# A change to a kernel

A Trainium2 kernel in raw Bass. Each change is traced through the code before it is run; then its result is given, and at the end why.

## The inputs

From the reference program:

~~~python
D_MODEL = 1024
BATCH = 1
SEQ = 256
DEPTH = 2
N_A_LAYERS = DEPTH // 2
N_B_LAYERS = DEPTH - N_A_LAYERS
PLE_DIM = 256
DN_ALPHA = (2.0 * DEPTH) ** 0.25
DN_BETA = (8.0 * DEPTH) ** -0.25
NORM_EPS = 1e-5
ML_HEADS = 8
ML_QK_DIM = D_MODEL // (2 * ML_HEADS)
ML_V_DIM = D_MODEL // ML_HEADS
ML_CHUNK = 64
ML_Q_END = ML_HEADS * ML_QK_DIM
ML_K_END = 2 * ML_HEADS * ML_QK_DIM
ML_V_END = ML_K_END + ML_HEADS * ML_V_DIM
ML_I_END = ML_V_END + ML_HEADS
ML_F_END = ML_I_END + ML_HEADS
ML_IN_COLS = ML_F_END + D_MODEL
MLA_HEADS = 8
MLA_NOPE_DIM = 128
MLA_ROPE_DIM = 64
MLA_V_DIM = 128
MLA_KV_RANK = 256
MLA_Q_RANK = 384
ROPE_THETA = 10000.0
ATTN_BLOCK = 128
PEER_HEADS = 8
PEER_N_KEYS = 128
PEER_N_EXPERTS = PEER_N_KEYS * PEER_N_KEYS
PEER_KEY_DIM = 256
PEER_HALF = PEER_KEY_DIM // 2
PEER_TOPK = 16
PEER_BLOCK = 128
DEPTH_2 = 1
HEAD_DIM = 64
NSA_HEADS = 8
NSA_KV_GROUPS = 2
NSA_REP = NSA_HEADS // NSA_KV_GROUPS
SB_HEADS = 8
CMP_BLOCK = 32
CMP_STRIDE = 16
def setup_inputs(seed=0):
    out = dict(first_inputs(seed))
    for name, value in second_inputs(seed + 1).items():
        if name != "x":
            out[name + "_2"] = value
    return out
def setup_inputs(seed=0):
    import zlib
    import numpy as np
    out = dict(_drawn_inputs(seed))
    spreads = {}
    factors = {'a_hn_g': 3.9,
     'kv_norm_g': 7.589,
     'b_q_norm_g': 8.0,
     'cmp_pos_k_2': 194.782,
     'cmp_pos_v_2': 24.387}
    for name, (base, spread) in spreads.items():
        noise = np.random.default_rng([zlib.crc32(name.encode()), seed]).standard_normal(out[name].shape)
        drawn = base * np.exp(spread * noise) if base else spread * noise
        out[name] = __import__('jax').numpy.asarray(drawn.astype(out[name].dtype))
    for name, factor in factors.items():
        out[name] = (out[name] * factor).astype(out[name].dtype)
    return out
~~~

## The kernel

This version passes the check below. Parts that the changes do not touch are left out, as marked.

~~~python
import math
from contextlib import ExitStack
import numpy as np
import concourse.bass as bass
from concourse import mybir
F32 = mybir.dt.float32
U32 = mybir.dt.uint32
I32 = mybir.dt.int32
ALU = mybir.AluOpType
ACT = mybir.ActivationFunctionType
AX = mybir.AxisListType.X
P = 128
D = 1024
T = 256
TB = T // P
# ... lines 16 to 37 left out
UNIT_BASE = tuple(sum(len(u) for u in UNIT_HEADS[:r]) for r in range(WINDOWS + 1))
UNITS = len(PAIRED)
CHOICES = UNIT_BASE[WINDOWS]
HD = 64
NCMP, CW = 15, 16
FF = 2816
FC = FF // P
SCALE = 1.0 / math.sqrt(HD)
SLOPES = [2.0 ** (-8.0 * (i + 1) / H) for i in range(H)]
FAR = 1e33
NEG = -1e30
ADA_COLS = (0, 1, 2, 3, 6, 7, 8, 9, 4, 5)
ADA_POOL = ADA_COLS[7:]
ADA_GATES = (10, 11)
SLOT = 4096
NW = 4
X_MIX, X_PEER, X_PLE = 1, 2, 3
X_LAYER = 3
X_HYBRID = DEPTH * X_LAYER + 1
SUM_SLOTS = ("sum", "move", "turn", "stats", "sqrt", "apply")
PLE_SLOTS = ("turn x", "move x", "gate 0a", "gate 0b", "gate 1a", "gate 1b", "product", "add")
MLA_SLOTS = ("turn x", "move x", "ckv", "cq a", "cq b", "kr", "rms", "rms sqrt", "rms scale", "turn c", "move c", "kn",
             "kvv", "q 0", "q 1", "move q", "rope")
NA = 4
ATT_SLOTS = NA + 7
OUT_SLOTS = ("out 0a", "out 0b", "out 1a", "out 1b", "add", "sqrt", "apply")
USTEPS = 5
CHOOSE_FROM = 5
PQ_SLOTS = CHOOSE_FROM + USTEPS * UNITS + 2
FIRST_UNITS = UNIT_BASE[2] - 1
FIRST_SLOTS = USTEPS * FIRST_UNITS + 6
RMS_SLOTS = ("rms", "rms sqrt", "rms apply")
NEXT_SLOTS = len(SUM_SLOTS) + len(PLE_SLOTS) + len(MLA_SLOTS) + ATT_SLOTS + len(OUT_SLOTS) + 2 + PQ_SLOTS
HYBRID = (dict(nsa=(9, 11, 13, 15), sb=(17, 22), ya=26, yb=30, n=33, pair=1),
          dict(nsa=tuple(range(9, 17)), sb=tuple(range(17, 21)), ya=26, yb=28, n=31, pair=2))
MIX_SLOTS = ("out 0a", "out 0b", "out 1a", "out 1b", "add", "sqrt", "apply", "turn", "move")
FGROUPS = tuple(tuple(range(c, min(c + 4, FC))) for c in range(0, FC, 4))
FFN_SLOTS = sum(2 * -(-len(g) // 2) for g in FGROUPS) + 2
DOWN_FIRST = 3
LAST_SLOTS = len(SUM_SLOTS) + len(PLE_SLOTS) + len(RMS_SLOTS) + HYBRID[0]["n"] + len(MIX_SLOTS) + FFN_SLOTS
NSA_HEADS = (((0, 1, 2, 3), (4, 5, 6, 7)), ((0, 2), (5, 7), (4, 6), (1, 3)))
# ... lines 79 to 85 stand in the diff
    done = 0
    for k in range(GROUPS):
        if k == 0:
            for _ in range(lead):
                next(slots)
                done += 1
        head(k)
        upto = min(n, lead + -(-(k + 1) * (n - lead) // over))
        while done < upto:
            next(slots)
            done += 1
        tail(k)
    assert done == n and next(slots, None) is None, (window, done, n)
def weave_parts(window, slots, head, tail):
    n, lead, over = PLAN[window]
    done = 0
    for k in range(GROUPS):
        if k == 0:
            for _ in range(lead):
                while next(slots) is None:
                    pass
                done += 1
        head(k)
        upto = min(n, lead + -(-(k + 1) * (n - lead) // over))
        first = True
        while done < upto:
            if next(slots) is not None:
                done += 1
            if first:
                tail(k)
                first = False
        if first:
            tail(k)
    assert done == n and next(slots, None) is None, (window, done, n)
def build(nc, a, out, dbg=None):
    with ExitStack() as ctx:
        program(nc, a, out, ctx, dbg or {})
def program(nc, a, out, ctx, dbg):
    def sb(name, shape, dt=F32):
        return ctx.enter_context(nc.sbuf_tensor(name, shape, dt))
    sems = {}
# ... lines 127 to 135 left out
    yt = sb("y_tok", [P, TB, D])
# ... lines 137 to 213 left out
    ada_part_in = [yt[:, i, :].rearrange("p (k n) -> p k n", k=2) for i in range(2)]
# ... lines 215 to 225 left out
    for tb in range(TB):
        c = carve(yt[:, 1 - tb, :])
# ... lines 228 to 246 left out
    N = dict(cb=c(TB, H, CW), cdist=c(TB, CW), dist=c(T), maskS=c(T), keep=c(T), vcm=c(H, HD), hid=c(2, CW),
             hidv=c(2, 4, CW), kc=c(2, CW), ga=c(24), w2=c(3, HD), m8=c(8), rv=c(2), cE=c(H, CW), cPT=c(P),
             cmx=c(H), csm=c(H), crc=c(H), mod=c(4, KC), bada=c(4, KC), ng=c(2, KC), gs=c(2, KC), posc=c(2, 16),
             kcv=c(4, T))
# ... lines 251 to 261 left out
    N.update(g1=zs[:, 0:D], g2=zs[:, D:2 * D])
    free_x = xT[:, :, P:T]
    b0.update(E=[free_x[:, 0:4, :], free_x[:, 4:8, :]], z=[zt[0]], t=[zt[1]], lk=[zt[2]], z1=[zt[3]])
    c = carve(yt[:, 1, :])
# ... lines 266 to 278 left out
    def _(pe):
# ... lines 280 to 311 left out
        def ada_load(j):
            i = nw[0]
            nw[0] += 1
            rec = dict(kind="w", src=rows(a["w_ada_2"][0], j * 512, 512), slot=i % NW, i=i, kc=KC, n=512, p=P, done=None)
            loads.append(rec)
            ada_order.append(j)
            ada_at[j] = (i % NW, 16 * (i // NW + 1), rec)
        def ada_sum(j):
            slot, _, rec = ada_at[j]
            pe.wait_ge(sem("ada_part"), ada_order.index(j) + 1)
            o = open_(f"ada{j}")
            close(mm(o[:, :], ones[:, :], ring[:, slot, (KC - 1) * 512:KC * 512]), f"ada{j}")
            last_use(rec, f"ada{j}")
        def aux(dst, src, key, after=None):
# ... lines 326 to 380 left out
        for nm, c0 in (("q", 0), ("k", H * QK)):
            w, rec = take(rows(win, c0, 512), KC, 512)
            for j in ADA_COLS[0:1] if nm == "q" else ADA_COLS[1:3]:
                ada_load(j)
            for ch in range(4):
                featT(f"{nm}{ch}", w, xT, slice(ch * P, (ch + 1) * P), KC)
                if nm == "k" and ch == 1:
                    ada_sum(ADA_COLS[0])
# ... lines 389 to 391 left out
        for tb in range(TB):
# ... lines 393 to 401 left out
        ada_sum(ADA_COLS[1])
        for half in range(2):
            w, rec = take(rows(win, A_V + half * 512, 512), KC, 512)
            for j in ADA_COLS[3:5] if half == 0 else ADA_COLS[5:6]:
                ada_load(j)
            for tb in range(TB):
                tok(f"v_{tb}_{half}", xT, w, cols(tb), 512, KC)
                if half == 0:
                    ada_sum(ADA_COLS[2 + tb])
            last_use(rec, f"v_1_{half}")
        ada_sum(ADA_COLS[4])
# ... lines 413 to 429 left out
        for tb in range(TB):
# ... lines 431 to 434 left out
        for h in range(H):
# ... lines 436 to 438 left out
            if h in (1, 2):
# ... lines 440 to 442 left out
                if half == 1:
                    ada_load(ADA_COLS[6])
            if h == 0:
                ada_sum(ADA_COLS[5])
# ... lines 447 to 450 left out
        for tb in range(TB):
            transposes("hT", hv, KC, tb, sem("h_ready"), tb + 1)
        for tb in range(TB):
# ... lines 454 to 456 left out
        def out0(tb, half, ks=range(KC)):
# ... lines 458 to 462 left out
        ada_sum(ADA_COLS[6])
# ... lines 464 to 526 left out
        def no_head(k):
            pass
        def sum_slots(l, tb):
# ... lines 530 to 540 left out
            for half in range(2):
                nm = f"pt{l}_{tb}_{half}"
                o = open_(nm)
                for k in range(4):
                    ins = nc.tensor.transpose(o[:, k * P:(k + 1) * P],
                                              yt[:, tb, half * 512 + k * P:half * 512 + (k + 1) * P], ident[:, :])
# ... lines 547 to 549 left out
            yield "sqrt"
# ... lines 551 to 570 left out
        def mla_slots(tb):
# ... lines 572 to 593 left out
            yield "rms sqrt"
            yield "rms scale"
            pe.wait_ge(sem("c_ready"), tb + 1)
            for nm, c0, n in ((f"ckvT_{tb}", 0, 2), (f"cqT_{tb}", KV_RANK, 3)):
                o = open_(nm)
                for k in range(n):
                    ins = nc.tensor.transpose(o[:, k * P:(k + 1) * P], yt[:, tb, c0 + k * P:c0 + (k + 1) * P],
# ... lines 601 to 685 left out
        def out_slots(tb):
# ... lines 687 to 697 left out
            yield "sqrt"
# ... lines 699 to 743 left out
            if half == 0 and part == 0:
                pe.wait_ge(sem("yT"), 2 * tb + 2)
            w, rec = key_w["out"]
            nm = f"mix2_{tb}_{half}"
            tok(nm, B[tb]["yT"], w, slice(0, P), 512, KC, ks=range(4 * part, 4 * part + 4))
            if part == 1:
                last_use(rec, nm)
        def gate_spread():
            for half in range(2):
                nm = f"g1_{half}"
                o = open_(nm)
                for c in range(4):
                    k = half * 4 + c
                    ins = mm(o[:, c * P:(c + 1) * P], adac[:, 4, k:k + 1].broadcast_to([P, P]), ident[:, :])
                close(ins, nm)
        def mix_slots():
            for half in range(2):
                for part in range(2):
                    out_piece(0, half, part)
                    if (half, part) == (0, 0):
                        b, k = place["bO_0"]
                        aux(N["g1"], a["bg1"], "hyb_gates", (bank_full[b], k + 1))
                        pe.wait_ge(sem("columns"), 1)
                        gate_spread()
                    yield f"out {half}{'ab'[part]}"
            yield "add"
            yield "sqrt"
            yield "apply"
            transposes("xT7", yt, KC, 0, xn_ready[0], 2)
            yield "turn"
            yield "move"
        def ffn_slots(tb):
            await_T("xT7", tb)
            for g, chs in enumerate(FGROUPS):
                n = len(chs) * P
                for nm, w_dram in ((f"fg{tb}_{g}", a["w_ffn_gate_2"][0]), (f"fu{tb}_{g}", a["w_ffn_up_2"][0])):
                    w, rec = take(rows(w_dram, chs[0] * P, n), KC, n)
                    o = open_(nm)
                    for e in range(len(chs)):
                        ins = feat(o, e * P, w, xT, slice(e * P, (e + 1) * P), range(KC), KC, cols(tb))
                        if e % 2 == 1:
# ... lines 785 to 790 stand in the diff
        down_n = [0]
        down_w = {}
        def down(tb, name, g, half, first, last):
            nm = f"{name}_{half}"
            chs = FGROUPS[g]
            if half == 0:
                pe.wait_ge(sem(f"hid{tb}"), g + 1)
                down_w[0] = take(a["w_ffn_down_2"][0][chs[0] * P:(chs[-1] + 1) * P, :].rearrange("(k p) n -> p k n", p=P),
                                 len(chs), D)
            w, rec = down_w[0]
            o = open_(nm) if g == first else bank(nm)
            held.add(place[nm][0])
            for k in range(len(chs)):
                ins = mm(o[:, :], B[tb]["hid"][:, chs[k], :], w[:, k, half * 512:half * 512 + 512],
                         g == first and k == 0, g == last and k == len(chs) - 1)
            if g == last:
                close(ins, nm)
                held.discard(place[nm][0])
                if half == 1:
                    last_use(rec, nm)
            elif half == 1:
                down_n[0] += 1
                ins.then_inc(sem("down_used"), 1)
                rec["done"] = (sem("down_used"), down_n[0])
        def down_first():
            for g in range(DOWN_FIRST):
                for half in range(2):
                    down(0, "dnA", g, half, 0, DOWN_FIRST - 1)
                    yield
        def hybrid_slots(tb):
            plan, X = HYBRID[tb], B[tb]
            w_in = a["w_in_2r"]
            n = (tb + 1) * P
            nsa_heads, sb_heads = NSA_HEADS[tb], SB_HEADS[tb]
            ng = len(nsa_heads)
            pend = {}
            touched = set()
            def rows_of(h):
                return slice((h % 2) * HD, (h % 2) * HD + HD)
            def key_rows(h):
                return slice(h // 4 * HD, h // 4 * HD + HD)
# ... lines 832 to 957 left out
                w, rec = pend["mg"]
                for e in (2 * part, 2 * part + 1):
                    ins = feat(bank(nm), e * P, w, xT, slice(e * P, (e + 1) * P), range(KC), KC, cols(tb))
                if part == 1:
                    close(ins, nm)
                    last_use(rec, nm)
            def merge(nm, w_dram, src, half):
                if half == 0:
                    pend[nm] = take(rows(w_dram, 0, D), 4, D)
                w, rec = pend[nm]
                name = f"{nm}_{tb}_{half}"
                o = open_(name)
                for e in range(4):
                    ins = feat(o, e * P, w, src, slice((half * 4 + e) * P, (half * 4 + e + 1) * P), range(4), 4,
                               slice(0, P))
                close(ins, name)
                if half == 1:
                    last_use(rec, name)
            def compress():
                nm = f"cp_{tb}"
                o = open_(nm)
                ck = X["ckin"].rearrange("p v l g n -> p (v l g n)")
                for kv in range(2):
                    w, rec = take(a[f"cmp_w1_{'kv'[kv]}_2"][0].rearrange("(l p) m -> p l m", p=P), 16, P)
                    if kv == 0:
                        pe.wait_ge(sem("ckin_ready"), 2 * tb + 2)
                    for l in range(16):
                        q = l % 4
                        c0 = (kv * 16 + (l - 1 if q == 3 else l)) * 16
                        ins = mm(o[32 * q:32 * q + 32, kv * P:(kv + 1) * P], ck[:, c0:c0 + 32], w[:, l, :],
                                 kv == 0 and l < 4, kv == 1 and l >= 12)
                    if kv == 0:
                        ins.then_inc(sem("cmp_used"), 1)
                        rec["done"] = (sem("cmp_used"), tb + 1)
                close(ins, nm)
                last_use(rec, nm)
            def gather_compressed():
                moved(pe, f"cp_{tb}")
                for kv in range(2):
                    nm = f"ch{kv}_{tb}"
# ... lines 998 to 1007 stand in the diff
                for g, s in enumerate(plan["sb"]):
                    if i == s + 3:
                        bL(g)
                for gs in paired(plan["nsa"], 0, False):
                    nS(gs)
                for gs in paired(plan["sb"], 0, False):
                    bS(gs)
                if i == 19:
                    cO()
                for gs in paired(plan["nsa"], 6, True):
                    nO(gs)
                for gs in paired(plan["sb"], 6, True):
                    bO(gs)
                if i == 0:
                    transposes("xT6", yt, KC, tb, xn_ready[tb], 1)
                if i == 2:
                    await_T("xT6", tb)
                for nm, c0, s in (("cmp", 512, 2), ("nq", 0, 4), ("kk", 1024, 6), ("bq", 1816, 12), ("bk", 2328, 14)):
                    if i in (s, s + 1):
                        proj(nm, c0, i - s)
                if i == 7:
                    compress()
                if i == 9:
                    gather_compressed()
                if i == 10:
                    w, rec = take(rows(w_in, 1536, 280), KC, 280)
                    tok(f"vv_{tb}", xT, w, cols(tb), 280, KC)
                    last_use(rec, f"vv_{tb}")
                if i == 11:
                    moved(pe, f"ch0_{tb}")
                    moved(pe, f"ch1_{tb}")
                    nm = f"kc_{tb}"
                    o = open_(nm)
                    close(mm(o[:, 0:2 * CW], N["w2"][:, 0:2, :].rearrange("p a b -> p (a b)"),
                             N["hid"].rearrange("p g n -> p (g n)")), nm)
                    nm = f"vc_{tb}"
                    o = open_(nm)
                    close(mm(o[:, 0:HD], N["hidv"].rearrange("p g r n -> p (g r n)"), N["w2"][:, 2, :]), nm)
                if i == 13:
                    moved(pe, f"kc_{tb}")
                    for e in range(2):
                        open_(f"cS{e}_{tb}")
                    for x in range(4):
                        for e in range(2):
                            nm = f"cS{e}_{tb}"
                            r = slice(e * HD, e * HD + HD)
                            ins = mm(bank(nm)[:, x * CW:(x + 1) * CW], X["qT"][r, x, :], N["kc"][r, e, :])
                            if x == 3:
                                close(ins, nm)
                if i == 16:
                    pend["bv"] = take(rows(w_in, 2840, 512), KC, 512)
                if i in (16, 17):
                    w, rec = pend["bv"]
                    tok(f"bv_{tb}", xT, w, cols(tb), 512, KC, ks=range(4 * (i - 16), 4 * (i - 16) + 4))
                    if i == 17:
                        last_use(rec, f"bv_{tb}")
                        pe.wait_ge(sem("cprobs"), tb + 1)
                        nm = f"cT_{tb}"
                        o = open_(nm)
                        close(nc.tensor.transpose(o[:, 0:P], N["cE"].rearrange("p h n -> p (h n)"), ident[:, :]), nm)
                if 18 <= i < 26:
                    mg((i - 18) // 2, i % 2)
                for half in range(2):
                    if i == plan["ya"] + half:
                        moved(pe, f"nO_{tb}")
                        merge("ya", a["w_proj_a_2"][0], X["oaT"], half)
# ... lines 1074 to 1081 stand in the diff
            yield from ple_slots(1, 0)
            yield from RMS_SLOTS
            yield from hybrid_slots(0)
            yield from mix_slots()
            yield from ffn_slots(0)
        for r, slots in enumerate((first_slots(), next_slots(0), next_slots(1), last_slots())):
            start(r)
            weave(r, slots, no_head, row_tail(r))
        fill = down_first()
        for nm in sum_slots(1, 1):
            if nm == "sum":
                next(fill)
            if nm == "turn":
                for _ in range(3):
                    next(fill)
        for nm in ple_slots(1, 1):
            if nm == "gate 1b":
                next(fill)
        aux(lnp[:, 0, :], a["nfg"], "lnp", (x_ready[1], X_LAYER + X_PEER))
        for nm in hybrid_slots(1):
            if nm == "hybrid 0":
                next(fill)
                aux(N["g2"], a["bg2"], "hyb_gates")
        for half in range(2):
            for part in range(2):
                out_piece(1, half, part)
        for g in range(DOWN_FIRST, len(FGROUPS)):
            for half in range(2):
                down(0, "dnB", g, half, DOWN_FIRST, len(FGROUPS) - 1)
        transposes("xT7", yt, KC, 1, xn_ready[1], 2)
        for _ in ffn_slots(1):
            pass
        for g in range(len(FGROUPS)):
            for half in range(2):
                down(1, "dn", g, half, 0, len(FGROUPS) - 1)
    @block.sync
    def _(sp):
        sp.dma_start(xT[:, :, :], a["xTin"].rearrange("(k p) t -> p k t", p=P)).then_inc(sem("xT_loaded"), 16)
        done_of = {}
        for r in loads:
            if r["kind"] == "w":
# ... lines 1123 to 1132 left out
        for tb in range(TB):
            sp.wait_ge(sem("out_ready"), tb + 1)
            sp.dma_start(out[tb * P:(tb + 1) * P, :], yt[:, tb, :]).then_inc(sem("out_done"), 16)
        sp.wait_ge(sem("out_done"), 16 * TB)
    @block.gpsimd
    def _(pool):
        step = Steps(pool, "pool_step")
# ... lines 1140 to 1159 left out
        for (l, i), at in SPREAD_AT.items():
# ... lines 1161 to 1247 left out
    def _(act):
        step = Steps(act, "act_step")
# ... lines 1250 to 1259 left out
        def sqrt(n):
            nsq[0] += 1
            act.wait_ge(sem("var_ready"), nsq[0])
            f(sdv[:, 0:n], var[:, 0:n], ACT.Sqrt).then_inc(sem("sd_ready"), 1)
# ... lines 1264 to 1289 left out
        sqrt(16)
# ... lines 1291 to 1294 left out
        for tb in range(TB):
            evac_T("hT", A["hT"], tb)
        sqrt(1)
# ... lines 1298 to 1326 left out
        def sum_slots(l, tb):
            yield "sum"
            act.wait_ge(sem("chosen"), UNIT_BASE[min(l * TB + tb + 2, WINDOWS)])
            for half in range(2):
                evac(f"pe{l}_{tb}_{half}", yt[:, tb, half * 512:half * 512 + 512], whole)
# ... lines 1332 to 1334 left out
            sqrt(1)
            yield "sqrt"
            yield "apply"
        def ple_slots(l, tb):
            def gate(half):
                evac(f"pg{l}_{tb}_{half}", yt[:, tb, half * 512:half * 512 + 512], whole, fn=ACT.Tanh, scale=0.5)
# ... lines 1341 to 1351 left out
        def mla_slots(tb):
# ... lines 1353 to 1355 left out
            act.dma_start(yt[:, tb, 640:1024], a["qng"]).then_inc(sem("mla_par"), 16)
            yield "move x"
            yield "ckv"
            evac(f"ckv_{tb}", yt[:, tb, 0:KV_RANK], lambda ps: ps[:, 0:KV_RANK])
            yield "cq a"
            yield "cq b"
            evac(f"cq_{tb}", yt[:, tb, KV_RANK:640], lambda ps: ps[:, 0:Q_RANK])
# ... lines 1363 to 1367 left out
            sqrt(2)
            yield "rms sqrt"
# ... lines 1370 to 1403 left out
        def out_slots(tb):
# ... lines 1405 to 1409 left out
            sqrt(1)
            yield "sqrt"
# ... lines 1412 to 1429 left out
        def first_slots():
            for i in range(FIRST_SLOTS):
# ... lines 1432 to 1435 left out
                if i == 1:
                    sqrt(1)
# ... lines 1438 to 1461 left out
        def rms_slots():
            yield "rms"
            sqrt(1)
            yield "rms sqrt"
# ... lines 1466 to 1476 left out
        def hybrid_slots(tb):
# ... lines 1478 to 1506 left out
            for i in range(plan["n"]):
# ... lines 1508 to 1577 left out
                    if i == 20 + 2 * m:
                        evac(f"mg_{tb}_{m}", X["sg"][m], split(4), fn=ACT.Tanh, scale=0.5)
                if tb == 1 and i == 2:
                    for half in range(2):
                        evac(f"dnA_{half}", yt[:, 0, half * 512:half * 512 + 512], whole)
                yield f"hybrid {i}"
        def mix_slots():
            for nm in MIX_SLOTS[:5]:
                yield nm
            sqrt(1)
            yield "sqrt"
            yield "apply"
            yield "turn"
            act.wait_ge(sem("mod_ready"), 2)
            evac_norm("xT7", 1, 0)
            yield "move"
        def ffn_slots(tb):
            for g, chs in enumerate(FGROUPS):
                for x in range(2):
                    for e in range(-(-len(chs) // 2)):
                        if x == 1 and e == 0:
                            evac(f"fg{tb}_{g}", B[tb]["hid"][:, chs[0]:chs[-1] + 1, :], split(len(chs)), fn=ACT.Silu)
                        yield f"ffn {g} {x} {e}"
            yield "ffn last silu"
            yield "ffn last product"
        def last_slots():
            yield from sum_slots(1, 0)
            yield from ple_slots(1, 0)
            yield from rms_slots()
            yield from hybrid_slots(0)
            yield from mix_slots()
            yield from ffn_slots(0)
        for r, slots in enumerate((first_slots(), next_slots(0), next_slots(1), last_slots())):
            weave(r, slots, row_head(r), row_tail(r))
        for _ in sum_slots(1, 1):
            pass
        for _ in ple_slots(1, 1):
            pass
        for _ in rms_slots():
            pass
        for _ in hybrid_slots(1):
# ... lines 1619 to 1627 stand in the diff
        v = nc.vector
        step = Steps(dve, "dve_step")
        nsq = [0]
        nln = [0]
        def norm_loaded():
            if nln[0] == 0:
                dve.wait_ge(sem("lnp"), 16)
            else:
                for e in range(2):
                    for half in range(2):
                        moved(dve, f"ln{nln[0] - 1}_{e}_{half}")
            nln[0] += 1
        def inverse_sd(n):
            nsq[0] += 1
            dve.wait_ge(sem("sd_ready"), nsq[0])
            step(v.reciprocal(rstd[:, 0:n], sdv[:, 0:n]))
        def ln_stats(src):
            for half in range(2):
                step.go(v.bn_stats(bnst[:, half, :], src[half]))
            step.wait()
            step(v.bn_aggr(mv[:, :], bnst[:, :, :].rearrange("p a b -> p (a b)")))
            v.tensor_scalar(var[:, 0:1], mv[:, 1:2], LN_EPS, None, ALU.add).then_inc(sem("var_ready"), 1)
        def ln_apply(tb, src, frees=(), fresh=True, y=None):
            y = yt[:, tb, :] if y is None else y
            inverse_sd(1)
            for half in range(2):
                ins = v.tensor_scalar(y[:, half * 512:half * 512 + 512], src[half], mv[:, 0:1], rstd[:, 0:1],
                                      ALU.subtract, ALU.mult)
                if frees:
                    free(ins, frees[half])
                    moved(dve, frees[half])
                else:
                    step(ins)
            if fresh:
                norm_loaded()
            step(v.tensor_tensor(y, y, lnp[:, 0, :], ALU.mult))
            v.tensor_tensor(xt[:, tb, :], y, lnp[:, 1, :], ALU.add).then_inc(x_ready[tb], 1)
        def halves(tb, t=yt):
            return [t[:, tb, 0:512], t[:, tb, 512:1024]]
        def residual(name, tb, half, t=yt):
            nm = f"{name}_{tb}_{half}"
# ... lines 1669 to 1672 left out
        def ada_part(j):
            slot, loaded, _ = ada_at[j]
            dve.wait_ge(slot_loaded[slot], loaded)
            w = ring[:, slot, :].rearrange("p (k n) -> p k n", k=KC)
            step(v.tensor_scalar(w[:, 0, :], w[:, 0, :], scT[:, 0:1], None, ALU.mult))
            for k in range(1, KC):
                ins = v.scalar_tensor_tensor(w[:, k, :], w[:, k, :], scT[:, k:k + 1], w[:, k - 1, :], ALU.mult, ALU.add)
                if k < KC - 1:
                    step(ins)
            ins.then_inc(sem("ada_part"), 1)
        def ada_column(j):
            ps = full(dve, f"ada{j}")
            at = ADA_COLS.index(j)
            for e in range(4):
                ins = v.tensor_tensor_reduce(out=junk[:, :], in0=ps[:, e * P:(e + 1) * P], in1=ident[:, :], scale=1.0,
                                             scalar=0.0, op0=ALU.mult, op1=ALU.add,
                                             accum_out=adac[:, at // 2, (at % 2) * 4 + e:(at % 2) * 4 + e + 1])
                if e < 3:
                    step(ins)
            free(ins, f"ada{j}")
            moved(dve, f"ada{j}")
        def ada_gate(j):
            i = ADA_GATES.index(j)
            g = N["g2"][:, i * 512:(i + 1) * 512]
            dve.wait_ge(sem("hyb_gates"), 32)
            ps = full(dve, f"ada{j}")
            free(v.tensor_tensor(g, ps[:, :], g, ALU.add), f"ada{j}")
            moved(dve, f"ada{j}")
# ... lines 1701 to 1718 left out
        for j in ADA_COLS[0:3]:
            ada_part(j)
# ... lines 1721 to 1751 left out
        ada_column(ADA_COLS[0])
        m_arg(0)
        m_arg(1)
        ada_part(ADA_COLS[3])
        for j in ADA_COLS[1:3]:
            ada_column(j)
        for j in ADA_COLS[4:6]:
            ada_part(j)
        ada_column(ADA_COLS[3])
        for h in range(H):
# ... lines 1762 to 1771 left out
            if h == 1:
                ada_column(ADA_COLS[4])
            if h == 3:
                ada_column(ADA_COLS[5])
# ... lines 1776 to 1790 left out
        for tb in range(TB):
# ... lines 1792 to 1804 left out
        ada_part(ADA_COLS[6])
# ... lines 1806 to 1810 left out
        ada_column(ADA_COLS[6])
# ... lines 1812 to 1827 left out
        def choose(n):
# ... lines 1829 to 1832 left out
            C = {k: t[:, 0:UH] if k in ("tsv", "tp", "cand") else t for k, t in choice[tb].items()}
# ... lines 1834 to 1879 left out
        for _ in choose(0):
            pass
# ... lines 1882 to 1899 left out
        def sum_slots(l, tb):
# ... lines 1901 to 1907 left out
            yield "sqrt"
# ... lines 1909 to 1911 left out
        def ple_slots(l, tb):
            def product(half):
# ... lines 1914 to 1916 left out
                free(v.scalar_tensor_tensor(yt[:, tb, cs], yt[:, tb, cs], 1.0, ps[:, :], ALU.add, ALU.mult),
# ... lines 1918 to 1928 left out
            v.scalar_tensor_tensor(xt[:, tb, :], yt[:, tb, :], 0.5, xt[:, tb, :], ALU.mult, ALU.add
# ... lines 1930 to 1939 left out
        def mla_slots(tb):
            ckv, cq = yt[:, tb, 0:KV_RANK], yt[:, tb, KV_RANK:640]
# ... lines 1942 to 1956 left out
            yield "rms sqrt"
# ... lines 1958 to 1960 left out
            v.scalar_tensor_tensor(cq, cq, rstd[:, 1:2], yt[:, tb, 640:1024], ALU.mult, ALU.mult
# ... lines 1962 to 2001 left out
        def out_slots(tb):
# ... lines 2003 to 2010 left out
            yield "sqrt"
# ... lines 2012 to 2071 left out
        def next_slots(tb):
            for i, nm in enumerate(sum_slots(0, tb)):
                if tb == 0 and 0 < i <= len(ADA_POOL):
                    ada_column(ADA_POOL[i - 1])
# ... lines 2076 to 2083 left out
        def sum_squares(tb):
            step(v.tensor_tensor_reduce(out=yt[:, tb, :], in0=xt[:, tb, :], in1=xt[:, tb, :], scale=1.0,
# ... lines 2086 to 2088 left out
        def rms_slots(tb, n):
# ... lines 2090 to 2092 left out
            yield "rms sqrt"
            yield
            inverse_sd(1)
            v.tensor_scalar(yt[:, tb, :], xt[:, tb, :], rstd[:, 0:1], None, ALU.mult).then_inc(xn_ready[tb], 1)
# ... lines 2097 to 2102 left out
        def hybrid_slots(tb):
# ... lines 2104 to 2158 left out
            for i in range(plan["n"]):
# ... lines 2160 to 2192 left out
                                ins = v.tensor_tensor(X["ckin"][:, kv, hf * 8:hf * 8 + 8, g, 0:w],
                                                      base[:, :, n0 + hf:n0 + hf + w],
                                                      pc[:, hf * 8:hf * 8 + 8].unsqueeze(2).broadcast_to([P, 8, w]), ALU.add)
                                if (g, hf) != (1, 1):
                                    step.go(ins)
                        ins.then_inc(sem("ckin_ready"), 1)
                if i == 12:
                    nm = f"vc_{tb}"
                    ps = full(dve, nm)
                    free(v.tensor_tensor(N["vcm"], ps[:, 0:HD].unsqueeze(1).broadcast_to([P, H, HD]),
                                         N["m8"].unsqueeze(2).broadcast_to([P, H, HD]), ALU.mult), nm)
                if i == 14:
                    for e in range(2):
                        nm = f"cS{e}_{tb}"
                        ps = full(dve, nm)
                        free(v.scalar_tensor_tensor(N["cE"][:, 4 * e:4 * e + 4, :],
                                                    ps[:, 0:4 * CW].rearrange("p (i n) -> p i n", n=CW), SCALE,
                                                    N["cb"][:, tb, 4 * e:4 * e + 4, :], ALU.mult, ALU.add), nm)
                    moved(dve, f"cS0_{tb}")
                    moved(dve, f"cS1_{tb}")
                    step(v.tensor_reduce(N["cmx"], N["cE"], AX, ALU.max))
                    v.tensor_tensor(N["cE"], N["cE"], N["cmx"].unsqueeze(2).broadcast_to([P, H, CW]), ALU.subtract
                                    ).then_inc(sem("c_arg"), 1)
                if i == 16:
                    dve.wait_ge(sem("c_exp"), tb + 1)
                    step(v.tensor_reduce(N["csm"], N["cE"], AX, ALU.add))
                    step(v.reciprocal(N["crc"], N["csm"]))
                    step(v.scalar_tensor_tensor(N["crc"], N["crc"], N["rv"][:, tb:tb + 1],
                                                N["ga"].rearrange("p (h e) -> p h e", e=3)[:, :, 0], ALU.mult, ALU.mult))
                    v.tensor_tensor(N["cE"], N["cE"], N["crc"].unsqueeze(2).broadcast_to([P, H, CW]), ALU.mult
                                    ).then_inc(sem("cprobs"), 1)
                for half in range(2):
                    for x, at in enumerate((plan["ya"], plan["yb"])):
                        if i == at + 1 + half:
                            moved(dve, f"mg_{tb}_{2 * half + x}")
                            sg = X["sg"][2 * half + x]
                            nm = f"y{'ab'[x]}_{tb}_{half}"
                            ps = full(dve, nm)
                            free(v.scalar_tensor_tensor(sg, sg, 1.0, ps[:, :].rearrange("p (k t) -> p k t", k=4),
                                                        ALU.add, ALU.mult), nm)
                            moved(dve, nm)
# ... lines 2234 to 2248 stand in the diff
            nm = f"{name}_{tb}_{half}"
            ps = full(dve, nm)
            free(v.scalar_tensor_tensor(yt[:, tb, cs], ps[:, :], scale, g[:, cs], ALU.mult, ALU.mult), nm)
            moved(dve, nm)
        def gated_add(tb):
            v.tensor_tensor(xt[:, tb, :], xt[:, tb, :], yt[:, tb, :], ALU.add).then_inc(x_ready[tb], 1)
        def mix_slots():
            yield "out 0a"
            dve.wait_ge(sem("hyb_gates"), 16)
            for half in range(2):
                nm = f"g1_{half}"
                g = N["g1"][:, half * 512:half * 512 + 512]
                ps = full(dve, nm)
                free(v.tensor_tensor(g, ps[:, :], g, ALU.add), nm)
                moved(dve, nm)
            yield "out 0b"
            gated_half("mix2", 0, 0, N["g1"], 0.5)
            yield "out 1a"
            yield "out 1b"
            gated_half("mix2", 0, 1, N["g1"], 0.5)
            yield
            gated_add(0)
            dve.wait_ge(x_ready[0], X_HYBRID)
            sum_squares(0)
            yield "add"
            yield "sqrt"
            yield
            inverse_sd(1)
            v.tensor_scalar(yt[:, 0, :], xt[:, 0, :], rstd[:, 0:1], None, ALU.mult).then_inc(xn_ready[0], 1)
            yield "apply"
            yield "turn"
            yield "move"
        def ffn_slots(tb):
            def product(g):
                chs = FGROUPS[g]
                h = B[tb]["hid"][:, chs[0]:chs[-1] + 1, :]
                moved(dve, f"fg{tb}_{g}")
                nm = f"fu{tb}_{g}"
                ps = full(dve, nm)
                free(v.tensor_tensor(h, h, ps[:, 0:len(chs) * P].rearrange("p (c t) -> p c t", t=P), ALU.mult), nm)
                moved(dve, nm)
                dve.sem_inc(sem(f"hid{tb}"), 1)
            for g, chs in enumerate(FGROUPS):
                for x in range(2):
                    for e in range(-(-len(chs) // 2)):
                        if g and x == 0 and e == 0:
                            product(g - 1)
                        yield f"ffn {g} {x} {e}"
            yield "ffn last silu"
            product(len(FGROUPS) - 1)
            yield "ffn last product"
        def last_slots():
            yield from sum_slots(1, 0)
            yield from ple_slots(1, 0)
            yield from rms_slots(0, X_LAYER + X_PLE)
            yield from hybrid_slots(0)
            yield from mix_slots()
            yield from ffn_slots(0)
        for r, slots in enumerate((first_slots(), next_slots(0), next_slots(1), last_slots())):
            weave_parts(r, slots, row_head(r), row_tail(r))
        for _ in sum_slots(1, 1):
            pass
        for _ in ple_slots(1, 1):
            pass
        for _ in rms_slots(1, X_LAYER + X_PLE):
            pass
        for _ in hybrid_slots(1):
            pass
        for half in range(2):
            gated_half("mix2", 1, half, N["g1"], 0.5)
        gated_add(1)
        for _ in rms_slots(1, X_HYBRID):
            pass
        def final_norm(tb):
            dve.wait_ge(x_ready[tb], X_HYBRID + 1)
            sum_squares(tb)
            inverse_sd(1)
            dve.wait_ge(sem("lnp"), 16 * 2)
            v.scalar_tensor_tensor(yt[:, tb, :], xt[:, tb, :], rstd[:, 0:1], lnp[:, 0, :], ALU.mult, ALU.mult
                                   ).then_inc(sem("out_ready"), 1)
        for half in range(2):
            cs = slice(half * 512, half * 512 + 512)
            nm = f"dnB_{half}"
            moved(dve, f"dnA_{half}")
# ... lines 2333 to 2343 stand in the diff
            ps = full(dve, nm)
            free(v.tensor_tensor(yt[:, 1, cs], ps[:, :], N["g2"][:, cs], ALU.mult), nm)
            moved(dve, nm)
        gated_add(1)
        final_norm(1)
def layouts(inputs):
    g = {k: np.asarray(v) for k, v in inputs.items()}
    bc = lambda v: np.ascontiguousarray(np.broadcast_to(v, (P,) + v.shape))
    cols = lambda v: np.ascontiguousarray(v.reshape(-1, P).T)
    d = {k: g[k] for k in ("a_w_in", "a_w_out", "kv_w_up", "b_w_dq", "b_w_out", "peer_w_q",
                           "ple_w_gate", "w_ada_2", "cmp_w1_k_2", "cmp_w1_v_2", "w_proj_a_2", "w_proj_b_2", "w_out_2", "w_ffn_gate_2", "w_ffn_up_2",
                           "w_ffn_down_2")}
    w = g["kv_w_down"]
    r1, r2 = w[:, KV_RANK:KV_RANK + RHALF], w[:, KV_RANK + RHALF:]
    d["kv_w_down_r"] = np.concatenate([w[:, :KV_RANK]] + [r1] * 4 + [r2] * 4, axis=1)
    w = g["b_w_uq"][0].reshape(Q_RANK, 2, 4, 192)
    d["b_w_uq_p"] = np.concatenate([w[..., :128].reshape(Q_RANK, 2, 512), w[..., 128:160].reshape(Q_RANK, 2, 128),
                                    w[..., 160:].reshape(Q_RANK, 2, 128)], axis=2).reshape(Q_RANK, 1536)
    w = g["w_in_2"][0]
    twice = lambda c0: [w[:, c0 + j * HD:c0 + (j + 1) * HD] for j in (0, 0, 1, 1)]
    d["w_in_2r"] = np.concatenate([w[:, :512]] + twice(512) + twice(640) + twice(768) + twice(1024)
                                   + [w[:, 896:1024], w[:, 1152:]], axis=1)
    d["cmp_w2"] = np.ascontiguousarray(np.stack([g["cmp_w2_k_2"][0]] * 2 + [g["cmp_w2_v_2"][0]], axis=1))
    d["x"] = g["x"][0]
    d["xTin"] = np.ascontiguousarray(g["x"][0].T)
    d["pT_wp"] = np.concatenate([g["p"][:, 0].transpose(0, 2, 1), g["ple_w_proj"]], axis=2)
    d["pos"] = bc(g["positions"][0])
    d["invf"] = np.tile((np.float32(THETA) ** (-np.arange(0, ROPE, 2, dtype=np.float32) / np.float32(ROPE))), 4)[:, None].astype(np.float32)
    gb = np.stack([g["ln_g"], g["ln_b"]], axis=2)
    d["lnp"] = np.ascontiguousarray(np.broadcast_to(gb[:, :, None], (DEPTH, 2, P, 2, D)))
    d["hng"] = bc(g["a_hn_g"][0])
    d["bif"] = np.ascontiguousarray(g["a_b_if"][0].T)
    d["kvg"] = bc(g["kv_norm_g"])
    d["qng"] = bc(g["b_q_norm_g"][0])
    d["keysT"] = np.ascontiguousarray(g["peer_sub_keys"].transpose(0, 4, 1, 2, 3).reshape(DEPTH, P, 2048))
    d["uv"] = np.concatenate([g["peer_u"], g["peer_v"]], axis=2).reshape(DEPTH * NEXP, 2 * D)
    d["cT"] = cols(g["c_2"][0])
    b = g["b_ada_2"][0].reshape(6, D)
    d["badaT"] = np.ascontiguousarray(np.stack([cols(b[i]) for i in (0, 1, 3, 4)], axis=1))
    d["bg1"], d["bg2"] = bc(b[2]), bc(b[5])
    d["ngT"] = np.ascontiguousarray(np.stack([cols(g["norm_mix_g_2"][0]), cols(g["norm_ffn_g_2"][0])], axis=1))
# ... lines 2385 to 2388 left out
def kernel(**inputs):
# ... lines 2390 to 2393 left out
    aps = {k: nc.dram_tensor("in_" + k, v.shape, mybir.dt.from_np(v.dtype), kind="ExternalInput").ap()
           for k, v in d.items()}
    out = nc.dram_tensor("out", (T, D), F32, kind="ExternalOutput").ap()
    build(nc, aps, out)
    r = run(nc, [{"in_" + k: v for k, v in d.items()}], core_ids=[0])
    return r.results[0]["out"].reshape(1, T, D)
~~~

## The check

Each version is built for the chip and then run in the instruction-level simulator with its race detector on. The run must end, and the outputs must be finite and agree with the reference within bounds. A version can fail by a data race, a semaphore race, a deadlock, NaN or inf, wrong values, a read of memory that it has not written, or a refusal by the build. The simulator fills memory that was never written with NaN and refuses most reads of bytes that still belong to an earlier tile. The race detector takes semaphore waits and drains, with what follows from them, as order. Queue order serves between TensorE's matmuls and transposes, except in the row-tile case below; on another engine it does not order a compute instruction's write after an earlier compute instruction's read, whatever the distance. It also counts as data races, when nothing orders them, two engines on one PSUM bank and 32-partition quadrant, reads included; two matmuls from different row tiles of one tiling mode into one bank and quadrant; and two Pool instructions in which different Q7 cores both read or both write the same 16 partitions, the cores being counted from each operand's start partition. A wait on an engine's compute instruction covers its earlier compute instructions. Most reads of SBUF or PSUM bytes last written under another tensor's name are refused, padding included.

## Change 1, to the kernel above

~~~diff
--- before.py
+++ after.py
@@ -79,7 +79,7 @@
 SB_HEADS = (((0, 2, 4, 6), (1, 3, 5, 7)), ((0, 2), (1, 3), (4, 6), (5, 7)))
 NSA_BEFORE = (0, 2 * len(NSA_HEADS[0]))
 SB_BEFORE = (0, len(SB_HEADS[0]))
-ADA_AT = {5: 10, 9: 11}
+ADA_AT = {0: 10, 2: 11}
 PLAN = ((FIRST_SLOTS, 5, GROUPS - 4), (NEXT_SLOTS, 0, GROUPS - 2), (NEXT_SLOTS, 0, GROUPS - 2), (LAST_SLOTS, 0, GROUPS - 2))
 def weave(window, slots, head, tail):
     n, lead, over = PLAN[window]
@@ -785,6 +785,10 @@
                             if e == len(chs) - 1:
                                 close(ins, nm)
                                 last_use(rec, nm)
+                                if tb == 1 and nm[1] == "g" and g in ADA_AT:
+                                    ada_load(ADA_AT[g])
+                                if tb == 1 and nm[1] == "g" and g - 1 in ADA_AT:
+                                    ada_sum(ADA_AT[g - 1])
                             yield f"ffn {nm} {e}"
             yield "ffn last silu"
             yield "ffn last product"
@@ -998,10 +1002,6 @@
                     o = open_(nm)
                     close(mm(o[:, 0:16], maskQ[:, kv * P:(kv + 1) * P], gatherT[:, :]), nm)
             for i in range(plan["n"]):
-                if tb == 1:
-                    for s, j in ADA_AT.items():
-                        if i == s + 3:
-                            ada_sum(j)
                 for g, s in enumerate(plan["nsa"]):
                     if i == s + 4:
                         nT(g)
@@ -1074,8 +1074,6 @@
                     if i == plan["yb"] + half:
                         moved(pe, f"bO_{tb}")
                         merge("yb", a["w_proj_b_2"][0], X["obT"], half)
-                if tb == 1 and i in ADA_AT:
-                    ada_load(ADA_AT[i])
                 yield f"hybrid {i}"
         def last_slots():
             yield from sum_slots(1, 0)
@@ -1619,9 +1617,9 @@
             pass
         sqrt(1)
         evac_norm("xT7", 1, 1)
-        sqrt(1)
-        for _ in ffn_slots(1):
-            pass
+        for nm in ffn_slots(1):
+            if nm == "ffn 5 0 0":
+                sqrt(1)
         sqrt(1)
     @block.vector
     def _(dve):
@@ -2234,15 +2232,6 @@
                             if x == 1:
                                 v.tensor_tensor(X["yT"][:, 4 * half:4 * half + 4, :], sg, X["sg"][2 * half], ALU.add
                                                 ).then_inc(sem("yT"), 1)
-                if tb == 1:
-                    for s, j in ADA_AT.items():
-                        if i == s + 2:
-                            ada_part(j)
-                        if i == s + 4:
-                            if j in ADA_GATES:
-                                ada_gate(j)
-                            else:
-                                ada_column(j)
                 yield f"hybrid {i}"
         def gated_half(name, tb, half, g, scale):
             cs = slice(half * 512, half * 512 + 512)
@@ -2333,11 +2322,16 @@
             ps = full(dve, nm)
             free(v.tensor_tensor(yt[:, 0, cs], ps[:, :], yt[:, 0, cs], ALU.add), nm)
             moved(dve, nm)
-        step(v.tensor_tensor(yt[:, 0, :], yt[:, 0, :], N["g2"], ALU.mult))
-        gated_add(0)
-        final_norm(0)
-        for _ in ffn_slots(1):
-            pass
+        for nm in ffn_slots(1):
+            for g, j in ADA_AT.items():
+                if nm == f"ffn {g} 0 1":
+                    ada_part(j)
+                if nm == f"ffn {g + 2} 0 0":
+                    ada_gate(j)
+            if nm == "ffn 5 0 0":
+                step(v.tensor_tensor(yt[:, 0, :], yt[:, 0, :], N["g2"], ALU.mult))
+                gated_add(0)
+                final_norm(0)
         for half in range(2):
             cs = slice(half * 512, half * 512 + 512)
             nm = f"dn_{half}"
~~~

### Trace

1. The diff, in order.
 - `ADA_AT` becomes `{0: 10, 2: 11}`. The keys now mean FFN groups instead of hybrid slots.
 - TensorE `ffn_slots`: for `tb == 1`, `ada_load` follows the close of `fg1_0` and `fg1_2`, and `ada_sum` follows the close of `fg1_1` and `fg1_3`. Touched: `loads`, ring slots, `ada_order`, semaphore `ada_part` and the PSUM banks of `ada10` and `ada11`.
 - TensorE `hybrid_slots(1)`: the two `ada_sum` and two `ada_load` calls go.
 - ScalarE: the `sqrt(1)` that preceded `ffn_slots(1)` moves to slot `ffn 5 0 0` (`var_ready`, `sd_ready`, `sdv`).
 - VectorE `hybrid_slots(1)`: `ada_part` and `ada_gate` go.
 - VectorE tail: `ffn_slots(1)` now carries `ada_part` at `ffn 0 0 1` and `ffn 2 0 1`, `ada_gate` at `ffn 2 0 0` and `ffn 4 0 0`, and the g2 multiply, `gated_add(0)` and `final_norm(0)` at `ffn 5 0 0`.

2. Do all the names compared occur? `FC` = 2816/128 = 22, so `FGROUPS` has six groups: five of 4 chunks and a last one of (20, 21). For groups 0 to 4 the slots are `ffn g x 0` and `ffn g x 1`; group 5 has only `ffn 5 x 0`. Thus `ffn 0 0 1`, `ffn 2 0 1`, `ffn 2 0 0`, `ffn 4 0 0` and `ffn 5 0 0` each occur once. On TensorE `e == len(chs) - 1` is 3 or 1, both odd, so it sits inside `if e % 2 == 1`. `nm[1] == "g"` picks `fg`. Each call happens once.

3. Ring. Let `fg1_0` be load m. Then `ada10` is m+1, `fu1_0` m+2, `fg1_1` m+3, `fu1_1` m+4, `fg1_2` m+5, `ada11` m+6, `fu1_2` m+7, `fg1_3` m+8, `fu1_3` m+9, `fg1_4` m+10. With `NW = 4`, `fg1_2` reuses the slot of `ada10`. The record's `done` must exist before TensorE needs m+5. `ada_sum(10)` calls `last_use(rec, "ada10")` just after `fg1_1`, ahead of taking m+4 and m+5. In the same way `fg1_4` (m+10) reuses the slot of `ada11` (m+6), whose sum follows `fg1_3` (m+8). Both sums precede the load that depends on them. The slot holds 4096 = 8*512 elements, the same as the ada view.

4. Can the load chain and VectorE block each other? Load m+1 reuses the slot of m-3. The preceding loads are dnB groups 3, 4, 5 as m-3, m-2, m-1. Group 3's record gets `rec["done"] = (sem("down_used"), down_n[0])` on half 1, which TensorE issues before `ffn_slots(1)`. VectorE reaches `ada_part(10)` at `ffn 0 0 1`, before `product(0)`; the preceding dnB adds need only closed banks and the `dnA` evacuations, which ScalarE issues in `hybrid_slots(1)`. It waits only on `slot_loaded`. TensorE waits at `ada_sum(10)` after `fg1_1`, and nothing that `ada_part(10)` needs lies beyond that wait. No cycle.

5. Second column. `ada_gate(10)` stands at `ffn 2 0 0`, after `product(1)`, which waits for `fu1_1`. TensorE issues `fg1_1`, `ada10`, `fu1_1`, so `full(dve, "ada10")` is met. `ada_part(11)` at `ffn 2 0 1` needs load m+6, which reuses the slot of m+2 (`fu1_0`, closed). SP issues m+5 first, which needs the sum of `ada10`: done without VectorE doing anything further. `ada_gate(11)` at `ffn 4 0 0` follows `product(3)`, which waits for `fu1_3`, later than `ada11`. It closes.

6. Values of `ada_part`. `ada_load` ran for `ADA_COLS[0:7]`, so the indices of 10 and 11 are 7 and 8 and the waits are 8 and 9. VectorE increments once per `ada_part`, seven times in the first layer, then the two gates in order. `ADA_POOL` is prepared elsewhere, and its code is left out; the relative order of all calls is the same. A wait for 8 can be met only by column 10's increment.

7. Data hazards in the ring slot. `slot_loaded` orders the DMA before VectorE's in-place products. Each product reading `w[:, k - 1, :]` follows a `step`. The last carries `.then_inc(sem("ada_part"), 1)`, which TensorE awaits before reading the last 512 columns. The next DMA waits for that matmul through `last_use`, and the semaphore chain covers VectorE too.

8. PSUM banks. Opens in the phase run `fg1_0, fu1_0, fg1_1, ada10, fu1_1, fg1_2, fu1_2, fg1_3, ada11, fu1_3, fg1_4, ...`. The body of `open_` is left out. PSUM has eight banks per the Trainium skill's PSUM page. A reuse would wait for an old evacuation: `fg` on ScalarE, `fu` and ada on VectorE. VectorE frees `ada10` at `ffn 2 0 0`, when only `fu1_1` is required of TensorE, seven or so opens before a rotation would return. `ada_sum` opens after the `fg` group has closed, so no partial group is interrupted. The visible order gives no cyclic wait.

9. ScalarE. Its `sqrt(1)` comes after `fg1_4` is evacuated (x == 1, e == 0 of group 4). VectorE reaches `ffn 5 0 0` after `product(4)`, which needs `moved(dve, "fg1_4")`: already issued on ScalarE. Then `sum_squares(0)` feeds `var_ready` and `inverse_sd(1)` waits on `sd_ready`. ScalarE stops meanwhile, but VectorE needs nothing else of it. The sqrt order remains rms of block 1, final 0, final 1 on both engines. Leaving the sqrt ahead of the FFN would have hung, and the hunk moves it.

10. `g2` and `yt[:, 0, :]`. `aux(N["g2"], a["bg2"], "hyb_gates")` still runs at hybrid 0, and `ada_gate` waits for 32. Both gates end in `moved(dve, ...)` by `ffn 4 0 0`, ahead of the multiply at `ffn 5 0 0` and the later reads for `dn`. The old code also kept `g2` alive over the whole FFN. `yt[:, 0, :]` holds dnA+dnB from before the loop; the printed FFN slots touch only `hid`, so it is intact.

11. VectorE write-after-read. `final_norm(0)` reads `rstd` without a wait of its own; `final_norm(1)` rewrites it. Between lie `product(5)` and the `dn` halves, each with `moved`, a wait on a later VectorE instruction, which covers the earlier read. `rstd` read for `xn_ready[1]` is followed by the dnB `moved` waits before its rewrite. `gated_add(0)` is awaited by `dve.wait_ge(x_ready[tb], X_HYBRID + 1)`, so `sum_squares` may overwrite `yt[:, 0, :]`.

12. Removed waits. The old `ada_part` and `ada_gate` in `hybrid_slots(1)` waited on VectorE at slots 7, 9, 11 and 13. Printed code there: slot 14 waits through `moved` on both `cS` banks before reading `cE`; its final subtract is covered at slot 16 by `c_exp`. The `ckin` writes go to disjoint parts and signal `ckin_ready`. The `vcm` write at slot 12 signals by `free`. Lines 2104 to 2192 are left out, so whether some write there leaned on those waits cannot be settled. Block 0 runs the printed lines without the ada calls, though woven with others.

13. Lifetimes. The `ada_part` reads of `scT` and the TensorE reads of `ones` now come while `B[1]["hid"]` is being written. The declarations of these names are left out. Nothing printed carves `scT` or `ones` from a reused region; `N` names neither. `adac` is not touched by `ada_gate`.

14. Weighing. Load order, counts, sqrt order and the g2 chain all close. The riskiest new access is the in-place product in the ring slot late in the run, closed by `ada_sum`'s wait on `ada_part` and by `last_use(rec, f"ada{j}")`. The remaining doubt is a hidden alias of `scT` or a hidden reliance on the removed waits, either of which would show as a data race or a stale read. The forecast is a pass.

Verdict before the run: it passes the check (chance of passing: 80 in 100).

### Result

The version passed the check. It also gave the right result on a Trainium2 chip.

## Why change 1 passed

A near version deadlocked:

~~~text
DeadlockException: Deadlock detected!
simulate(): machine quiescent with 15 timeline(s) still parked — deadlock:
  Core 0: ACT waits for DVE, DVE waits for ACT.
  Core 0: ACT is stuck at I-12989 (Activation, kernel.py:1250): var_ready (Sem179) is 15 and must be >= 16. DVE I-17133 (TensorScalarPtr, k
~~~

From that version to this one:

~~~diff
--- before.py
+++ after.py
@@ -80,5 +80,5 @@
 NSA_BEFORE = (0, 2 * len(NSA_HEADS[0]))
 SB_BEFORE = (0, len(SB_HEADS[0]))
-ADA_AT = {0: 10, 1: 11}
+ADA_AT = {0: 10, 2: 11}
 PLAN = ((FIRST_SLOTS, 5, GROUPS - 4), (NEXT_SLOTS, 0, GROUPS - 2), (NEXT_SLOTS, 0, GROUPS - 2), (LAST_SLOTS, 0, GROUPS - 2))
 def weave(window, slots, head, tail):
@@ -788,6 +788,6 @@
                                 if tb == 1 and nm[1] == "g" and g in ADA_AT:
                                     ada_load(ADA_AT[g])
-                                if tb == 1 and nm[1] == "g" and g - 2 in ADA_AT:
-                                    ada_sum(ADA_AT[g - 2])
+                                if tb == 1 and nm[1] == "g" and g - 1 in ADA_AT:
+                                    ada_sum(ADA_AT[g - 1])
                             yield f"ffn {nm} {e}"
             yield "ffn last silu"
@@ -1618,7 +1618,7 @@
         sqrt(1)
         evac_norm("xT7", 1, 1)
-        sqrt(1)
-        for _ in ffn_slots(1):
-            pass
+        for nm in ffn_slots(1):
+            if nm == "ffn 5 0 0":
+                sqrt(1)
         sqrt(1)
     @block.vector
@@ -2325,7 +2325,7 @@
         for nm in ffn_slots(1):
             for g, j in ADA_AT.items():
-                if nm == f"ffn {g + 1} 0 1":
+                if nm == f"ffn {g} 0 1":
                     ada_part(j)
-                if nm == f"ffn {g + 3} 0 0":
+                if nm == f"ffn {g + 2} 0 0":
                     ada_gate(j)
             if nm == "ffn 5 0 0":
~~~

The easiest place to break is the ScalarE `sqrt(1)` for `final_norm(0)`. Its `var_ready` comes from VectorE only at `ffn 5 0 0`, after `product(0)` to `product(4)`. Each product first needs `moved(dve, f"fg{tb}_{g}")`, which the ScalarE evacuation provides. This version places `if nm == "ffn 5 0 0": sqrt(1)` inside the ScalarE loop, after the evacuations of `fg1_0` to `fg1_4`, so both engines meet there.

The near version ran `sqrt(1)` before any evacuation in `ffn_slots(1)`. Its message fits: "ACT is stuck", `var_ready` "is 15 and must be >= 16", and "DVE waits for ACT". Likely VectorE stood at `product(0)`; the message is cut off before naming that wait.

The near version had a likely second cycle, not run alone. Its loads were `ada10` m+1, `fu1_0` m+2, `fg1_1` m+3, `ada11` m+4 and `fu1_1` m+5. With `NW = 4`, `fu1_1` needs the slot of `ada10`, released only by an `ada_sum` issued after `fg1_2`, behind `fu1_1` on TensorE. Summing at `g - 1`, with `ADA_AT = {0: 10, 2: 11}`, releases each slot in time.

The deciding rule is from the code: on an in-order engine, a wait must not precede work that its producer needs. The message confirms the first cycle.

The trace in hindsight. The forecast was right. Step 9 decided it, naming the cycle that the near version ran into: "Leaving the sqrt ahead of the FFN would have hung". Step 3 closed the ring cycle as well: the sums of `ada10` and `ada11` precede loads m+5 and m+10.

The recount gives six groups, loads m+1 to m+10, and seven opens after `ada10` before an eighth.

Step 8 rested on the left-out `open_`, step 12 on left-out VectorE lines, step 13 on left-out declarations, and step 6 partly on unseen `ADA_POOL` code. The passing run settles those doubts for the simulator, and the chip gave the right result in its own run.

To carry over. When work on one engine is moved past a loop whose steps wait on another engine, move the partner engine's wait to the matching slot. When ring loads are added between others, check that each slot's last use is issued before the load `NW` places later is needed.
